# A change to a kernel

A Trainium2 kernel in raw Bass. Each change is traced through the code before it is run; then its result is given, and at the end why.

## The inputs

From the reference program:

~~~python
D_MODEL = 1024
BATCH = 1
SEQ = 128
DEPTH = 2
DEC_BATCH = 1
DEC_SEQ = 512
PAST_LEN = 256
GRID_W = 64
HEAD_DIM = 64
MIX_W = D_MODEL
H_A = 6
A_W = H_A * HEAD_DIM
H_B = 6
KV_B = 2
B_W = H_B * HEAD_DIM
H_C = 4
DIFF_HD = 32
C_W = H_C * 2 * DIFF_HD
CONV_W = 3
CHUNK = 64
Q_BLOCK = 128
ROPE_THETA = 10000.0
D_FF = 2816
N_EXP = 8
TOP_K = 2
D_FF_E = 1408
N_DENSE = (DEPTH + 1) // 2
N_MOE = DEPTH // 2
EPS = 1e-6
SPLIT_SIZES = (3 * A_W, A_W, 2 * H_A, 2 * H_A, B_W, KV_B * HEAD_DIM, KV_B * HEAD_DIM, C_W, C_W, C_W)
IN_COLS = 3 * A_W + A_W + 4 * H_A + B_W + 2 * KV_B * HEAD_DIM + 3 * C_W
kernel_name = 'hymba_deltanet_gqa_diff_dit_step'
~~~

The reference program's inputs, by name, type and shape:

~~~text
x_prompt: float32 [1, 128, 1024]
x_sample: float32 [1, 512, 1024]
state_delta: float32 [1, 2, 2, 6, 64, 64]
cache_gqa_k: float32 [1, 2, 256, 2, 64]
cache_gqa_v: float32 [1, 2, 256, 2, 64]
cache_diff_k: float32 [1, 2, 256, 4, 2, 32]
cache_diff_v: float32 [1, 2, 256, 4, 64]
c: float32 [1, 1024]
c_ctx: float32 [1024]
ada_w: float32 [2, 1024, 6144]
ada_b: float32 [2, 6144]
norm_mix: float32 [2, 1024]
norm_ffn: float32 [2, 1024]
w_in: float32 [2, 1024, 2968]
conv_w: float32 [2, 3, 1152]
dn_a_log: float32 [2, 2, 6]
dn_dt_bias: float32 [2, 2, 6]
dn_norm: float32 [2, 64]
gqa_q_norm: float32 [2, 64]
gqa_k_norm: float32 [2, 64]
diff_lambda: float32 [2, 4, 32]
diff_norm: float32 [2, 64]
w_out: float32 [2, 1024, 1024]
ffn_w_gu: float32 [1, 1024, 5632]
ffn_w_down: float32 [1, 2816, 1024]
moe_router: float32 [1, 1024, 8]
moe_w_gu: float32 [1, 8, 1024, 2816]
moe_w_down: float32 [1, 8, 1408, 1024]
final_norm: float32 [1024]
~~~

## The kernel

This version passes the check below. Parts that the changes do not touch are left out, as marked.

~~~python
import math
from contextlib import ExitStack, contextmanager
import numpy as np
import concourse.bass as bass
from concourse import mybir
# ... lines 6 to 11 stand in the diff
P = 128
D = 1024
KC = D // P
T = 640
NT = T // P
DEPTH = 2
HD = 64
HA = 6
# ... lines 20 to 22 left out
TM = IN_COLS - FM
Z0, BE0, AR0, QB0, KB0, VB0, QC0, KCC0, VC0 = 0, 384, 396, 408, 792, 920, 1048, 1304, 1560
TMT = TM // 4
PAST = 256
HB, KVB = 6, 2
HC, DHC = 4, 32
# ... lines 29 to 34 stand in the diff
C_ID, C_ONE, C_U, C_SL, C_LV = 0, 1, 2, 4, 6
NCONST = C_LV + 2 * NLEV
KEYS = P + PAST + 4 * P
class Chain:
    def __init__(self, eng, sem):
        self.eng, self.sem, self.n = eng, sem, 0
    def __call__(self, ins):
        self.n += 1
        ins.then_inc(self.sem, 1)
        self.eng.wait_ge(self.sem, self.n)
@contextmanager
def stage(nc, names):
    at = nc.next_id()
    sems = {n: nc.alloc_semaphore(f"{n}_{at}") for n in names.split()}
    with nc.Block() as block:
        yield block, sems
    nc.clear_and_free_semaphores(list(sems.values()))
    nc.all_engine_barrier()
def bcast_mid(ap, n):
    return ap.unsqueeze(1).to_broadcast([ap.shape[0], n, ap.shape[1]])
def bcast_last(ap, n):
    return ap.unsqueeze(2).to_broadcast([ap.shape[0], ap.shape[1], n])
class Kernel:
    def __init__(self, nc, i, o, ctx):
        self.nc, self.i, self.o = nc, i, o
        def sb(name, shape, dt=F32):
            return ctx.enter_context(nc.sbuf_tensor(name, shape, dt))
        self.ps = ctx.enter_context(nc.psum_tensor("ps", [P, 8, 512], F32))
        self.xT = sb("xT", [P, KC, T])
        self.hT = sb("hT", [P, KC, T])
        self.cst = sb("cst", [P, NCONST, P])
        self.cols = sb("cols", [P, 112 + 94])
# ... lines 67 to 72 stand in the diff
        return self.cst[:, n, :]
    def prologue(self):
        nc, i, ps = self.nc, self.i, self.ps
        NW = 24
        SL = 4
        with ExitStack() as scope:
            def sb(name, shape, dt=F32):
                return scope.enter_context(nc.sbuf_tensor(name, shape, dt))
# ... lines 81 to 87 stand in the diff
                def _(sp):
                    sp.dma_start(self.cst[:], i["consts"]).then_inc(s["consts_in"], 16)
                    for r0, n, src, half in (
                            (0, 96, i["ada_b"].rearrange("l (c p) -> (l c) p", p=P), 0),
                            (96, 8, i["c_ctx"].rearrange("(c p) -> c p", p=P), 0),
# ... lines 93 to 97 left out
                        sp.dma_start(rows[r0:r0 + n, half, :], src).then_inc(s["rows_in"], 16)
                    sp.dma_start(xin[:, 0, :], i["x_prompt"][0]).then_inc(s["x_in"], 16)
                    sp.dma_start(xin[:, 1:NT, :], i["x_sample"][0].rearrange("(t p) d -> p t d", p=P)
                                 ).then_inc(s["x_in"], 16)
                    for n in range(NW):
                        if n >= SL:
                            sp.wait_ge(s["mod_mm"], n - SL + 1)
# ... lines 105 to 110 stand in the diff
                    pe.wait_ge(s["rows_in"], 7 * 16)
                    for half, n in ((0, 112), (1, 94)):
                        pe.transpose(ps[:, half, 0:n], rows[0:n, half, :], self.ident[0:n, 0:n]
                                     ).then_inc(s["row_turned"], 1)
                    pe.wait_ge(s["x_in"], 32)
                    for t in range(NT):
                        for g in range(2):
                            n = 2 * t + g
                            if n >= 4:
                                pe.wait_ge(s["x_out"], n - 3)
# ... lines 121 to 123 left out
                            mm.then_inc(s["x_turned"], 1)
                    pe.wait_ge(s["cond"], 1)
                    for n in range(NW):
                        pe.wait_ge(s[f"w_in{n % SL}"], 16 * (n // SL + 1))
# ... lines 128 to 132 left out
                        mm.then_inc(s["mod_mm"], 1)
                @block.scalar
                def _(act):
                    act.wait_ge(s["cols_out"], 2)
                    act.activation(self.condT[:].rearrange("p k s -> p s k"),
                                   self.cols[:, 96:112].rearrange("p (s k) -> p s k", s=2),
                                   ACT.Silu).then_inc(s["cond"], 1)
# ... lines 140 to 143 left out
                    dve.tensor_copy(self.cols[:, 0:112], ps[:, 0, 0:112]).then_inc(s["cols_out"], 1)
                    dve.tensor_copy(self.cols[:, 112:206], ps[:, 1, 0:94]).then_inc(s["cols_out"], 1)
# ... lines 146 to 164 left out
    def norm(self, mul, add):
        nc, ps, xT, hT = self.nc, self.ps, self.xT, self.hT
# ... lines 167 to 171 left out
                def _(act):
                    for k in range(0, KC, 2):
                        act.activation(sq[:, k], xT[:, k], ACT.Square).then_inc(s["squared"], 1)
                    act.wait_ge(s["ms"], 2)
                    act.activation(rstd[:], rstd[:], ACT.Sqrt).then_inc(s["root"], 1)
                    for k in range(KC):
                        act.wait_ge(s["scaled"], KC + k + 1)
                        for j, (a, b) in enumerate(STREAMS):
                            act.activation(hT[:, k, a:b], sq[:, k, a:b], ACT.Identity, scale=mul(k, j),
                                           bias=add(k, j) if add else 0.0).then_inc(s["moved"], 1)
# ... lines 182 to 184 left out
                        dve.tensor_tensor(sq[:, k], xT[:, k], xT[:, k], ALU.mult).then_inc(s["scaled"], 1)
# ... lines 186 to 195 left out
                        dve.tensor_tensor(sq[:, k], xT[:, k], rstd[:], ALU.mult).then_inc(s["scaled"], 1)
                @block.tensor
                def _(pe):
                    for k in range(KC):
                        if k % 2:
                            pe.wait_ge(s["scaled"], k // 2 + 1)
                        else:
                            pe.wait_ge(s["squared"], k // 2 + 1)
                        for j, (a, b) in enumerate(STREAMS):
                            mm = pe.matmul(ps[:, j, 0:b - a], self.ones, sq[:, k, a:b],
                                           start=(k == 0), stop=(k == KC - 1))
                    mm.then_inc(s["summed"], 1)
    def mixer(self, l):
        nc, i, ps = self.nc, self.i, self.ps
        with ExitStack() as scope:
            def sb(name, shape, dt=F32):
                return scope.enter_context(nc.sbuf_tensor(f"{name}_{l}", shape, dt))
# ... lines 213 to 228 left out
    def in_proj(self, l):
        nc, i, ps, tm = self.nc, self.i, self.ps, self.tm
        w = i["w_in"][l].rearrange("(c p) n -> p c n", p=P)
        SL = 3
# ... lines 233 to 235 left out
        with ExitStack() as scope:
            def sb(name, shape, dt=F32):
                return scope.enter_context(nc.sbuf_tensor(f"{name}_{l}", shape, dt))
# ... lines 239 to 247 left out
                def _(sp):
                    for n, (kind, c0, width) in enumerate(tiles):
                        m = n - SL
                        if m >= 0:
                            if m < 3:
                                sp.wait_ge(s["fm_mm"], 3 * (m + 1))
                            else:
                                sp.wait_ge(s["tm_mm"], NT * (m - 2))
                        sp.dma_start(view(n), w[:, :, c0:c0 + width]).then_inc(s[f"w_in{n % SL}"], 16)
                @block.gpsimd
                def _(pool):
                    pool.memset(pad[:, :, 0:1], 0.0).then_inc(s["padded"], 1)
                    pool.memset(pad[:, :, 129:131], 0.0).then_inc(s["padded"], 1)
                    pool.memset(pad[:, :, PADW - 1:PADW], 0.0).then_inc(s["padded"], 1)
# ... lines 262 to 341 left out
    def delta_prep(self, l):
        nc, i, ps, tm, qkv, bg = self.nc, self.i, self.ps, self.tm, self.qkv, self.bg
        with ExitStack() as scope:
            def sb(name, shape, dt=F32):
                return scope.enter_context(nc.sbuf_tensor(f"{name}_{l}", shape, dt))
# ... lines 347 to 354 left out
                def _(sp):
                    for j, name in enumerate(("dn_a_log", "dn_dt_bias")):
                        sp.dma_start(ab[:, j], i[name][l].partition_broadcast(P)).then_inc(s["par_in"], 16)
# ... lines 358 to 434 left out
    def delta_scan(self, l):
        nc, i, ps, qkv, bg = self.nc, self.i, self.ps, self.qkv, self.bg
        kqT, eg = self.kqT, self.eg
        W = HA * P
        with ExitStack() as scope:
            def sb(name, shape, dt=F32):
                return scope.enter_context(nc.sbuf_tensor(f"{name}_{l}", shape, dt))
            XT = sb("XT", [P, NT, 2, HA, P])
            AT = sb("AT", [P, NT, 2, HA, P])
            with ExitStack() as inner:
                def sbi(name, shape, dt=F32):
                    return inner.enter_context(nc.sbuf_tensor(f"{name}_{l}", shape, dt))
# ... lines 447 to 567 left out
            S = sb("S", [P, 2, 2, 3, HD])
# ... lines 569 to 579 left out
            with stage(nc, names) as (block, s):
# ... lines 581 to 593 left out
                def _(pool):
                    pool.memset(S[:, 0], 0.0).then_inc(s["s_zero"], 1)
                    for n, (st, t, d) in enumerate(steps):
                        pool.tensor_tensor(kd[d][:, t], qkv[:, t, HA:2 * HA, :], bcast_last(eg[:, 1, d, t, :], HD),
                                           ALU.mult).then_inc(s["kd"], 1)
# ... lines 599 to 642 left out
                def _(dve):
# ... lines 644 to 651 left out
                    for n0 in range(0, len(steps), 2):
# ... lines 653 to 671 left out
                        for n in (n0, n0 + 1):
# ... lines 673 to 675 left out
                            if n < 2:
                                first = d == 0
                            else:
                                first = n0 < 6
# ... lines 680 to 692 left out
    def attn_prep_and_attend(self, l):
        nc, i, ps, tm, mixed = self.nc, self.i, self.ps, self.tm, self.mixed
        lam_init = 0.8 - 0.6 * math.exp(-0.3 * l)
        with ExitStack() as scope:
            def sb(name, shape, dt=F32):
                return scope.enter_context(nc.sbuf_tensor(f"{name}_{l}", shape, dt))
# ... lines 699 to 706 left out
            with ExitStack() as inner:
                def sbi(name, shape, dt=F32):
                    return inner.enter_context(nc.sbuf_tensor(f"{name}_{l}", shape, dt))
# ... lines 710 to 724 left out
                with stage(nc, names) as (block, s):
# ... lines 726 to 821 left out
                    def _(pe):
# ... lines 823 to 829 left out
                        for t in range(NT):
# ... lines 831 to 842 left out
                            mm.then_inc(s["turned"], 1)
            NP = 4
            pr = sb("probs", [P, NP, 768])
# ... lines 846 to 860 left out
            def values(t, kt, kind, h):
                c0 = (h // 3) * HD if kind == "B" else h * HD
                base = VB0 if kind == "B" else VC0
                if t == 0:
                    return tm[:, 0, base + c0:base + c0 + HD]
                if kt < 2:
                    return (vB if kind == "B" else vC)[:, kt, c0:c0 + HD]
                return tm[:, kt - 1, base + c0:base + c0 + HD]
            with stage(nc, "scores smax nmax probs rsum a_done pturn p_out pv o_out chain sc1") as (block, s):
                @block.tensor
                def _(pe):
                    def scores(m):
                        kind, t, h, mp = maps[m]
                        if m >= 2:
                            pe.wait_ge(s["probs"], m - 1)
                        k0, k1 = keys(t)
                        if kind == "B":
# ... lines 878 to 886 left out
                        mm.then_inc(s["scores"], 1)
                    def finish(u):
                        kind, t, h, ms = units[u]
                        n = nkeys(t) // P
                        pe.wait_ge(s["a_done"], u + 1)
                        if u >= 1:
                            pe.wait_ge(s["p_out"], u)
# ... lines 894 to 896 left out
                        mm.then_inc(s["pturn"], 1)
                    def weigh(u):
                        kind, t, h, ms = units[u]
                        n = nkeys(t) // P
                        pe.wait_ge(s["p_out"], u + 1)
# ... lines 902 to 917 left out
                def _(dve):
                    chain = Chain(dve, s["chain"])
                    def smax(m):
                        kind, t, h, mp = maps[m]
                        n = nkeys(t)
                        scale = HD ** -0.5 if kind == "B" else DHC ** -0.5
                        dve.wait_ge(s["scores"], m + 1)
                        sc = ps[:, 2 * (m % 2):2 * (m % 2) + 2, :].rearrange("p b n -> p (b n)")[:, 0:n]
                        dve.tensor_reduce(st[:, m % 8, 0:1], sc, AX.X, ALU.max).then_inc(s["smax"], 1)
                        dve.wait_ge(s["smax"], m + 1)
                        dve.tensor_scalar(st[:, m % 8, 1:2], st[:, m % 8, 0:1], -scale, None, ALU.mult).then_inc(s["nmax"], 1)
                    def combine(u):
# ... lines 930 to 948 left out
                            dve.tensor_copy(oC[:, t, h], ps[:, 6 + u % 2, 0:HD]).then_inc(s["o_out"], 1)
# ... lines 950 to 960 left out
                def _(act):
                    def probs(m, u):
                        kind, t, h, mp = maps[m]
                        n = nkeys(t)
                        scale = HD ** -0.5 if kind == "B" else DHC ** -0.5
# ... lines 966 to 1001 left out
                def _(act):
                    act.wait_ge(s["ms"], 1)
                    act.activation(dr[:], dr[:], ACT.Sqrt).then_inc(s["root"], 1)
                    for n in range(0, 2 * NT, 2):
                        self.mix_out(act.copy, act, s, n)
# ... lines 1007 to 1017 left out
    def mix_out(self, copy, eng, s, n):
        t, g = divmod(n, 2)
        eng.wait_ge(s["turned"], n + 1)
        copy(self.hT[:, 4 * g:4 * g + 4, t * P:(t + 1) * P],
             self.ps[:, n % 8, :].rearrange("p (c q) -> p c q", c=4)).then_inc(s["dve_out" if g else "act_out"], 1)
    def out_proj(self, l):
        nc, i, ps = self.nc, self.i, self.ps
        with ExitStack() as scope:
            w = scope.enter_context(nc.sbuf_tensor(f"w_out_{l}", [P, KC, D], F32))
            with stage(nc, "w0 w1 w2 w3 mm added") as (block, s):
                @block.sync
                def _(sp):
                    for q in range(4):
                        sp.dma_start(w[:, :, q * 256:(q + 1) * 256], i["w_out"][l].rearrange("(c p) n -> p c n", p=P)
                                     [:, :, q * 256:(q + 1) * 256]).then_inc(s[f"w{q}"], 16)
                @block.tensor
                def _(pe):
                    for m in range(KC):
                        pe.wait_ge(s[f"w{m // 2}"], 16)
                        if m >= 4:
                            pe.wait_ge(s["added"], 2 * (m - 3))
                        for k in range(KC):
                            for j, (a, b) in enumerate(STREAMS):
                                mm = pe.matmul(ps[:, 2 * (m % 4) + j, 0:b - a], w[:, k, m * P:(m + 1) * P], self.hT[:, k, a:b],
                                               start=(k == 0), stop=(k == KC - 1))
                        mm.then_inc(s["mm"], 1)
                @block.vector
                def _(dve):
                    for m in range(KC):
                        dve.wait_ge(s["mm"], m + 1)
                        for j, (a, b) in enumerate(STREAMS):
# ... lines 1049 to 1070 stand in the diff
                    sp.dma_start(io[:], i["iota"].partition_broadcast(P)).then_inc(s["io"], 16)
                @block.tensor
                def _(pe):
                    pe.wait_ge(s["w_in"], 16)
                    for t in range(NT):
                        for k in range(KC):
# ... lines 1077 to 1090 stand in the diff
                    dve.wait_ge(s["mm"], 1)
# ... lines 1092 to 1112 stand in the diff
        with ExitStack() as scope:
            def sb(name, shape, dt=F32):
                return scope.enter_context(nc.sbuf_tensor(f"{name}_{l}", shape, dt))
            wg = sb("w_gu_ring", [P, FC, 2, KC, P])
            wd = sb("w_dn_ring", [P, 4, FC, P])
            act_t = sb("act", [P, FC, T])
            names = "gu silu prod dn added chain gb gbo " + " ".join(f"g{j}" for j in range(FC)) + \
                " " + " ".join(f"d{j}" for j in range(4))
            gb = sb("gate_bc", [P, T]) if gT is not None else None
            sel = sb("sel", [NE, NE, P]) if gT is not None else None
            if gT is not None:
                names += " sel"
            with stage(nc, names) as (block, s):
                @block.sync
                def _(sp):
                    if gT is not None:
                        sp.dma_start(sel[:], i["sel"]).then_inc(s["sel"], 16)
                    def load(e, j):
                        for half in range(2):
                            sp.dma_start(wg[:, j, half], w_gu(e, half, j)).then_inc(s[f"g{j}"], 16)
# ... lines 1133 to 1138 left out
                    with sp.Fori(1, n_exp) as e:
                        for j in range(FC):
                            sp.wait_ge(s["gu"], e * FC - FC + j + 1)
# ... lines 1142 to 1208 left out
                def _(dve):
                    def body(e):
# ... lines 1211 to 1215 left out
                        for j in range(FC):
                            for q, (a, b) in enumerate(STREAMS):
                                dve.wait_ge(s["silu"], (e * FC + j) * 2 + q + 1)
                                y = act_t[:, j, a:b]
                                ins = dve.tensor_tensor(y, y, ps[:, 4 * (j % 2) + 2 + q, 0:b - a], ALU.mult)
                                if gT is not None:
                                    ins.then_inc(s["chain"], 1)
                                    dve.wait_ge(s["chain"], (e * FC + j) * 2 + q + 1)
                                    ins = dve.tensor_tensor(y, y, gb[:, a:b], ALU.mult)
# ... lines 1225 to 1235 left out
    def store(self):
        nc, ps = self.nc, self.ps
        with ExitStack() as scope:
            y = scope.enter_context(nc.sbuf_tensor("y_out", [P, NT, D], F32))
            with stage(nc, "turned out_act out_dve stored") as (block, s):
                @block.tensor
                def _(pe):
                    for n in range(2 * NT):
                        t, g = divmod(n, 2)
                        if n >= 8:
                            pe.wait_ge(s["out_dve" if g else "out_act"], t - 3)
                        for c in range(4):
                            mm = pe.transpose(ps[:, n % 8, c * P:(c + 1) * P], self.hT[:, 4 * g + c, t * P:(t + 1) * P], self.ident)
                        mm.then_inc(s["turned"], 1)
                @block.scalar
                def _(act):
                    for t in range(NT):
                        act.wait_ge(s["turned"], 2 * t + 1)
                        act.copy(y[:, t, 0:512], ps[:, (2 * t) % 8, :]).then_inc(s["out_act"], 1)
                @block.vector
                def _(dve):
                    for t in range(NT):
                        dve.wait_ge(s["turned"], 2 * t + 2)
                        dve.tensor_copy(y[:, t, 512:D], ps[:, (2 * t + 1) % 8, :]).then_inc(s["out_dve"], 1)
                @block.sync
                def _(sp):
                    for t in range(NT):
                        sp.wait_ge(s["out_act"], t + 1)
                        sp.wait_ge(s["out_dve"], t + 1)
                        dst = self.o["yp"][0] if t == 0 else self.o["ys"][0, (t - 1) * P:t * P, :]
                        sp.dma_start(dst, y[:, t]).then_inc(s["stored"], 16)
                    sp.wait_ge(s["stored"], 16 * NT)
def build_program(nc, i, o, stop=None):
    with ExitStack() as ctx:
        k = Kernel(nc, i, o, ctx)
        k.prologue()
        for l in range(DEPTH):
            k.norm(lambda c, j: k.amul[:, l, 0, c, j:j + 1], lambda c, j: k.mod[:, l, 0, c, j:j + 1])
            k.mixer(l)
            k.norm(lambda c, j: k.amul[:, l, 1, c, j:j + 1], lambda c, j: k.mod[:, l, 3, c, j:j + 1])
            if l == 0:
                w1 = i["ffn_w_gu"][0].rearrange("(c p) (h e j n) -> p h e j c n", p=P, h=2, e=2, n=P)
# ... lines 1278 to 1288 stand in the diff
    a = np.arange(P)
    r, c = a[:, None], a[None, :]
    t = [r == c, np.ones((P, P)), r <= c, r >= c, r > c, r < c]
    for d in range(2):
        j, i_ = r, c
        for lev in range(NLEV):
# ... lines 1295 to 1299 left out
    pos = np.arange(4 * P)
    row, col = (pos // 64).astype(np.float32), (pos % 64).astype(np.float32)
    parts = []
    for hd in (HD, DHC):
        nf = hd // 4
        inv = np.float32(10000.0) ** (-np.arange(nf, dtype=np.float32) / np.float32(nf))
        ang = np.stack([row[:, None] * inv, col[:, None] * inv], axis=1)
        cs, sn = np.cos(ang), np.sin(ang)
        parts.append(np.stack([cs, cs], axis=2).reshape(4 * P, hd))
        parts.append(np.stack([-sn, sn], axis=2).reshape(4 * P, hd))
    rope = np.concatenate(parts, axis=1).astype(np.float32).reshape(4, P, 192).transpose(1, 0, 2)
    sel = np.zeros((NE, NE, P), np.float32)
# ... lines 1312 to 1318 stand in the diff
        "moe_w_gu", "moe_w_down", "final_norm"]
_OUTS = {"yp": (1, P, D), "ys": (1, 4 * P, D), "state": (1, DEPTH, 2, HA, HD, HD), "gk": (1, DEPTH, P, KVB, HD),
         "gv": (1, DEPTH, P, KVB, HD), "dk": (1, DEPTH, P, HC, 2, DHC), "dv": (1, DEPTH, P, HC, HD)}
def kernel(**inputs):
    import concourse.bacc as bacc
    from concourse.bass_utils import run_bass_kernel_spmd
    nc = bacc.Bacc("TRN2", target_bir_lowering=False, num_devices=1)
    arrays, ins, outs = {}, {}, {}
    given = {n: np.ascontiguousarray(inputs[n]) for n in _INS}
    given.update(shape_constants())
    for name, a in given.items():
        arrays[f"in_{name}"] = a
        ins[name] = nc.dram_tensor(f"in_{name}", a.shape, mybir.dt.from_np(a.dtype), kind="ExternalInput").ap()
    for name, shape in _OUTS.items():
        outs[name] = nc.dram_tensor(f"out_{name}", shape, F32, kind="ExternalOutput").ap()
# ... lines 1334 to 1336 left out
~~~

## The check

Each version is built for the chip and then run in the instruction-level simulator with its race detector on. The run must end, and the outputs must be finite and agree with the reference within bounds. A version can fail by a data race, a semaphore race, a deadlock, NaN or inf, wrong values, a read of memory that it has not written, or a refusal by the build. The simulator fills memory that was never written with NaN and refuses most reads of bytes that still belong to an earlier tile.

## Change 1, to the kernel above

~~~diff
--- before.py
+++ after.py
@@ -6,6 +6,7 @@
 F32 = mybir.dt.float32
 I32 = mybir.dt.int32
 U32 = mybir.dt.uint32
+F32R = mybir.dt.float32r
 ACT = mybir.ActivationFunctionType
 ALU = mybir.AluOpType
 AX = mybir.AxisListType
@@ -29,6 +30,8 @@
 DFF = 1408
 FC = DFF // P
 NE = 8
+BLK = 256
+RMAX = 2 * T // BLK + NE - 1
 EPS = 1e-6
 STREAMS = ((0, P), (P, T))
 NLEV = 7
@@ -67,6 +70,8 @@
         self.condT = sb("condT", [P, KC, 2])
         self.mod = sb("mod", [P, DEPTH, 6, KC, 2])
         self.amul = sb("amul", [P, DEPTH, 2, KC, 2])
+        self.slots_h = nc.dram_tensor("slots_h", [(RMAX + 1) * BLK, D], F32).ap()
+        self.slots_y = nc.dram_tensor("slots_y", [RMAX * BLK, D], F32).ap()
         self.ident = self.cst[:, C_ID, :]
         self.ones = self.cst[:, C_ONE, :]
     def c(self, n):
@@ -81,7 +86,8 @@
             xin = sb("xin", [P, NT, D])
             rows = sb("rows", [P, 2, P])
             wr = sb("ada_ring", [P, SL, KC, 512])
-            names = "consts_in x_in rows_in row_turned cols_out cond x_turned x_out mod_mm mod_out chain " + \
+            zero = sb("zeros", [P, 2 * D])
+            names = "zeroed filled consts_in x_in rows_in row_turned cols_out cond x_turned x_out mod_mm mod_out chain " + \
                 " ".join(f"w_in{s}" for s in range(SL))
             with stage(nc, names) as (block, s):
                 @block.sync
@@ -105,6 +111,14 @@
                         l, j = divmod(n, 12)
                         sp.dma_start(wr[:, n % SL], i["ada_w"][l].rearrange("(c p) n -> p c n", p=P)
                                      [:, :, j * 512:(j + 1) * 512]).then_inc(s[f"w_in{n % SL}"], 16)
+                    sp.wait_ge(s["zeroed"], 1)
+                    for r in range(RMAX + 1):
+                        sp.dma_start(self.slots_h[r * BLK:(r + 1) * BLK].rearrange("(p a) d -> p (a d)", a=2), zero[:]
+                                     ).then_inc(s["filled"], 16)
+                    sp.wait_ge(s["filled"], 16 * (RMAX + 1))
+                @block.gpsimd
+                def _(pool):
+                    pool.memset(zero[:], 0.0).then_inc(s["zeroed"], 1)
                 @block.tensor
                 def _(pe):
                     pe.wait_ge(s["consts_in"], 16)
@@ -1049,22 +1063,39 @@
                             x = self.xT[:, m, a:b]
                             dve.scalar_tensor_tensor(out=x, in0=ps[:, 2 * (m % 4) + j, 0:b - a], scalar=self.mod[:, l, 2, m, j:j + 1],
                                                      in1=x, op0=ALU.mult, op1=ALU.add).then_inc(s["added"], 1)
-    def router(self, gT):
+    def moe(self, l):
+        nc, i, ps = self.nc, self.i, self.ps
+        slots_h, slots_y = self.slots_h, self.slots_y
+        with ExitStack() as outer:
+            def sbo(name, shape, dt=F32):
+                return outer.enter_context(nc.sbuf_tensor(name, shape, dt))
+            pos = sbo("slot_of_choice", [P, 2, NT], U32)
+            w = sbo("choice_weight", [P, NT, 2])
+            meta = sbo("round_table", [P, RMAX + 2], I32)
+            self.route(pos, w, meta)
+            self.rounds(meta)
+            self.combine(l, pos, w)
+    def route(self, pos, w, meta):
         nc, i, ps = self.nc, self.i, self.ps
         with ExitStack() as scope:
             def sb(name, shape, dt=F32):
                 return scope.enter_context(nc.sbuf_tensor(name, shape, dt))
             rw = sb("router_w", [P, KC, NE])
+            htok = sb("h_tokens", [P, NT, D])
             lg = sb("logits", [P, NT, NE])
             top = sb("top", [P, NT, 8])
             idx = sb("top_idx", [P, NT, 8], U32)
             idf = sb("top_idx_f", [P, NT, 2])
-            w = sb("top_w", [P, NT, 2])
             e = sb("top_e", [P, NT, 1])
-            io = sb("iota8", [P, NE])
-            ga = sb("gate_a", [P, NT, NE])
-            gb = sb("gate_b", [P, NT, NE])
-            with stage(nc, "w_in mm chain diff expd gate turned io") as (block, s):
+            io = sb("iota", [P, 16])
+            oh = sb("chosen", [P, 2, NT, NE])
+            both = sb("chosen_both", [P, NT, NE])
+            blocks = sb("blocks", [P, NE])
+            ends = sb("block_ends", [P, 2, NE])
+            tmp = sb("route_tmp", [P, 16, NE])
+            posf = sb("slot_f", [P, 2, NT])
+            metaf = sb("round_table_f", [P, RMAX + 2])
+            with stage(nc, "w_in io mm chain diff expd both count turned h_act h_dve slots scattered") as (block, s):
                 @block.sync
                 def _(sp):
                     sp.dma_start(rw[:], i["moe_router"][0].rearrange("(c p) e -> p c e", p=P)).then_inc(s["w_in"], 16)
@@ -1077,14 +1108,26 @@
                             mm = pe.matmul(ps[:, 0, t * NE:(t + 1) * NE], self.hT[:, k, t * P:(t + 1) * P], rw[:, k, :],
                                            start=(k == 0), stop=(k == KC - 1))
                     mm.then_inc(s["mm"], 1)
-                    pe.wait_ge(s["gate"], 1)
-                    for t in range(NT):
-                        mm = pe.transpose(ps[0:NE, 1 + t // 4, (t % 4) * P:(t % 4 + 1) * P], ga[:, t, :], self.ident)
-                    mm.then_inc(s["turned"], 1)
+                    for n in range(2 * NT):
+                        t, g = divmod(n, 2)
+                        if n >= 6:
+                            pe.wait_ge(s["h_dve" if g else "h_act"], t - 2)
+                        for c in range(4):
+                            mm = pe.transpose(ps[:, 2 + n % 6, c * P:(c + 1) * P], self.hT[:, 4 * g + c, t * P:(t + 1) * P], self.ident)
+                        mm.then_inc(s["turned"], 1)
+                    pe.wait_ge(s["both"], 1)
+                    for t in range(NT + 1):
+                        for u in range(min(t + 1, NT)):
+                            mm = pe.matmul(ps[:, 1, t * NE:(t + 1) * NE], self.c(C_SL + 1) if u == t else self.ones, both[:, u, :],
+                                           start=(u == 0), stop=(u == min(t, NT - 1)))
+                    mm.then_inc(s["count"], 1)
                 @block.scalar
                 def _(act):
                     act.wait_ge(s["diff"], 1)
                     act.activation(e[:], e[:], ACT.Exp).then_inc(s["expd"], 1)
+                    for t in range(NT):
+                        act.wait_ge(s["turned"], 2 * t + 1)
+                        act.copy(htok[:, t, 0:512], ps[:, 2 + (2 * t) % 6, :]).then_inc(s["h_act"], 1)
                 @block.vector
                 def _(dve):
                     chain = Chain(dve, s["chain"])
@@ -1092,21 +1135,289 @@
                     dve.wait_ge(s["io"], 16)
                     chain(dve.tensor_copy(lg[:].rearrange("p t e -> p (t e)"), ps[:, 0, 0:NT * NE]))
                     for t in range(NT):
-                        chain(dve.max(top[:, t], lg[:, t]))
-                        chain(dve.max_index(idx[:, t], top[:, t], lg[:, t]))
+                        dve.max(top[:, t], lg[:, t])
+                    chain(dve.nop())
+                    for t in range(NT):
+                        dve.max_index(idx[:, t], top[:, t], lg[:, t])
+                    dve.tensor_tensor(e[:], top[:, :, 1:2], top[:, :, 0:1], ALU.subtract).then_inc(s["diff"], 1)
+                    dve.wait_ge(s["diff"], 1)
                     chain(dve.tensor_copy(idf[:], idx[:, :, 0:2]))
-                    dve.tensor_tensor(e[:], top[:, :, 1:2], top[:, :, 0:1], ALU.subtract).then_inc(s["diff"], 1)
+                    for t in range(NT):
+                        for q in range(2):
+                            dve.tensor_scalar(oh[:, q, t], io[:, 0:NE], idf[:, t, q:q + 1], None, ALU.is_equal)
+                    chain(dve.nop())
+                    dve.tensor_tensor(both[:], oh[:, 0], oh[:, 1], ALU.add).then_inc(s["both"], 1)
                     dve.wait_ge(s["expd"], 1)
                     chain(dve.tensor_scalar(w[:, :, 1:2], e[:], 1.0, None, ALU.add))
                     chain(dve.reciprocal(w[:, :, 0:1], w[:, :, 1:2]))
                     chain(dve.tensor_tensor(w[:, :, 1:2], w[:, :, 0:1], e[:], ALU.mult))
                     for t in range(NT):
-                        chain(dve.tensor_scalar(ga[:, t], io[:], idf[:, t, 0:1], w[:, t, 0:1], ALU.is_equal, ALU.mult))
-                        chain(dve.tensor_scalar(gb[:, t], io[:], idf[:, t, 1:2], w[:, t, 1:2], ALU.is_equal, ALU.mult))
-                    dve.tensor_tensor(ga[:], ga[:], gb[:], ALU.add).then_inc(s["gate"], 1)
-                    dve.wait_ge(s["turned"], 1)
-                    chain(dve.tensor_copy(gT[0:NE, 0:512], ps[0:NE, 1, :]))
-                    chain(dve.tensor_copy(gT[0:NE, 512:T], ps[0:NE, 2, 0:P]))
+                        dve.wait_ge(s["turned"], 2 * t + 2)
+                        dve.tensor_copy(htok[:, t, 512:D], ps[:, 2 + (2 * t + 1) % 6, :]).then_inc(s["h_dve"], 1)
+                    dve.wait_ge(s["count"], 1)
+                    cnt = ps[:, 1, NT * NE:(NT + 1) * NE]
+                    chain(dve.tensor_scalar(blocks[:], cnt, 0.0, None, ALU.is_gt))
+                    for q in range(1, -(-T // BLK)):
+                        chain(dve.tensor_scalar(ends[:, 0], cnt, float(q * BLK), None, ALU.is_gt))
+                        chain(dve.tensor_tensor(blocks[:], blocks[:], ends[:, 0], ALU.add))
+                    chain(dve.tensor_copy(ends[:, 0], blocks[:]))
+                    for n, step in enumerate((1, 2, 4)):
+                        a, b = n % 2, 1 - n % 2
+                        chain(dve.tensor_copy(ends[:, b, 0:step], ends[:, a, 0:step]))
+                        chain(dve.tensor_tensor(ends[:, b, step:], ends[:, a, step:], ends[:, a, 0:NE - step], ALU.add))
+                    chain(dve.tensor_tensor(tmp[:, 0:16], bcast_mid(ends[:, 1], 16), bcast_last(io[:], NE), ALU.is_le))
+                    chain(dve.tensor_reduce(metaf[:, 0:RMAX + 1], tmp[:, 0:RMAX + 1], AX.X, ALU.add))
+                    chain(dve.tensor_scalar(metaf[:, 0:RMAX + 1], metaf[:, 0:RMAX + 1], float(NE - 1), None, ALU.min))
+                    chain(dve.tensor_copy(metaf[:, RMAX + 1:RMAX + 2], ends[:, 1, NE - 1:NE]))
+                    chain(dve.tensor_copy(meta[:], metaf[:]))
+                    chain(dve.tensor_tensor(blocks[:], ends[:, 1], blocks[:], ALU.subtract))
+                    chain(dve.tensor_scalar(blocks[:], blocks[:], float(BLK), None, ALU.mult))
+                    chain(dve.tensor_tensor(tmp[:, 0:NT], ps[:, 1, 0:NT * NE].rearrange("p (t e) -> p t e", e=NE),
+                                            bcast_mid(blocks[:], NT), ALU.add))
+                    for q in range(2):
+                        chain(dve.tensor_tensor(oh[:, q], oh[:, q], tmp[:, 0:NT], ALU.mult))
+                        chain(dve.tensor_reduce(posf[:, q], oh[:, q], AX.X, ALU.add))
+                    dve.tensor_copy(pos[:], posf[:]).then_inc(s["slots"], 1)
+                @block.gpsimd
+                def _(pool):
+                    pool.wait_ge(s["slots"], 1)
+                    for t in range(NT):
+                        pool.wait_ge(s["h_act"], t + 1)
+                        pool.wait_ge(s["h_dve"], t + 1)
+                        for q in range(2):
+                            pool.indirect_dma_start(self.slots_h, bass.IndirectOffsetOnAxis(pos[:, q, t:t + 1], 0),
+                                                    htok[:, t, :], None).then_inc(s["scattered"], 16)
+                    pool.wait_ge(s["scattered"], 16 * 2 * NT)
+    def rounds(self, meta):
+        nc, i, ps = self.nc, self.i, self.ps
+        SL = 3
+        GU, W3 = 2 * KC * P, 2 * KC * P + D
+        last = [9, 10, 8]
+        loads = [4, 4, 3]
+        wgu = i["moe_w_gu"][0].rearrange("e (c p) (h j n) -> e p h j c n", p=P, h=2, n=P)
+        wdn = i["moe_w_down"][0].rearrange("e (j p) n -> e j p n", p=P)
+        yv = self.slots_y.rearrange("(r a p) d -> r p a d", a=2, p=P)
+        hv = self.slots_h.rearrange("(r a p) d -> r p a d", a=2, p=P)
+        with ExitStack() as scope:
+            def sb(name, shape, dt=F32):
+                return scope.enter_context(nc.sbuf_tensor(name, shape, dt))
+            raw = sb("w_raw", [P, SL, W3])
+            whi = sb("w_hi", [P, SL, W3], F32R)
+            wlo = sb("w_lo", [P, SL, W3], F32R)
+            hblk = sb("h_block", [P, 2, D])
+            hhi = sb("h_hi", [P, KC, BLK], F32R)
+            hlo = sb("h_lo", [P, KC, BLK], F32R)
+            sg = sb("silu_g", [P, 2, BLK])
+            ahi = sb("act_hi", [P, 2, BLK], F32R)
+            alo = sb("act_lo", [P, 2, BLK], F32R)
+            y = sb("y_block", [P, 2, D])
+            TB = (2, 3, 0, 1)
+            names = ("blk_in turned h_hi h_lo w_hi w_lo gu silu prod a_hi a_lo dn y_act y_dve y_store y_free "
+                     + " ".join(f"raw{q}" for q in range(SL)))
+            def gu(t, j, half, k):
+                o = (half * KC + k) * P
+                return t[:, j % SL, o:o + P]
+            def dn(t, j, half):
+                return t[:, j % SL, GU + 512 * half:GU + 512 * half + 512]
+            def quarter(n):
+                return n // 2, 4 * (n % 2)
+            with stage(nc, names) as (block, s):
+                @block.sync
+                def _(sp):
+                    def load_w(e, j):
+                        q = j % SL
+                        for half in range(2):
+                            o = half * KC * P
+                            sp.dma_start(raw[:, q, o:o + KC * P].rearrange("p (c n) -> p c n", c=KC),
+                                         wgu[e, :, half, j]).then_inc(s[f"raw{q}"], 16)
+                        sp.dma_start(raw[:, q, GU:W3], wdn[e, j]).then_inc(s[f"raw{q}"], 16)
+                    rounds = sp.value_load(meta[0:1, RMAX + 1:RMAX + 2], min_val=1, max_val=RMAX)
+                    e0 = sp.value_load(meta[0:1, 0:1], min_val=0, max_val=NE - 1)
+                    sp.dma_start(hblk[:], hv[0]).then_inc(s["blk_in"], 16)
+                    for j in range(SL):
+                        load_w(e0, j)
+                    with sp.Fori(0, rounds) as r:
+                        sp.wait_ge(s["turned"], 4 * r + 4)
+                        sp.dma_start(hblk[:], hv[r + 1]).then_inc(s["blk_in"], 16)
+                        e = sp.value_load(meta[0:1, bass.ds(r, 1)], min_val=0, max_val=NE - 1)
+                        for j in range(SL, FC):
+                            sp.wait_ge(s["w_hi"], 11 * r + (j - SL) + 1)
+                            sp.wait_ge(s["w_lo"], 11 * r + (j - SL) + 1)
+                            load_w(e, j)
+                        en = sp.value_load(meta[0:1, bass.ds(r + 1, 1)], min_val=0, max_val=NE - 1)
+                        for j in range(SL):
+                            sp.wait_ge(s["w_hi"], 11 * r + last[j] + 1)
+                            sp.wait_ge(s["w_lo"], 11 * r + last[j] + 1)
+                            load_w(en, j)
+                    sp.wait_ge(s["blk_in"], 16 * rounds + 16)
+                    for q in range(SL):
+                        sp.wait_ge(s[f"raw{q}"], 48 * (loads[q] * rounds + 1))
+                @block.tensor
+                def _(pe):
+                    rounds = pe.value_load(meta[0:1, RMAX + 1:RMAX + 2], min_val=1, max_val=RMAX)
+                    pe.nop().then_inc(s["dn"], 11)
+                    def turn(r):
+                        pe.wait_ge(s["blk_in"], 16 * r + 16)
+                        for n in range(4):
+                            a, c0 = quarter(n)
+                            for c in range(4):
+                                mm = pe.transpose(ps[:, TB[n], c * P:(c + 1) * P], hblk[:, a, (c0 + c) * P:(c0 + c + 1) * P], self.ident)
+                            mm.then_inc(s["turned"], 1)
+                    def down(r, j):
+                        pe.wait_ge(s["a_lo"], 11 * r + j + 1)
+                        if j == 0:
+                            pe.wait_ge(s["y_act"], 2 * r + 2)
+                            pe.wait_ge(s["y_dve"], 2 * r + 2)
+                        for a in range(2):
+                            for n, (x, wt) in enumerate(((ahi, whi), (ahi, wlo), (alo, whi))):
+                                for half in range(2):
+                                    mm = pe.matmul(ps[:, 4 + 2 * a + half, :], x[:, j % 2, a * P:(a + 1) * P], dn(wt, j, half),
+                                                   start=(j == 0 and n == 0), stop=(j == FC - 1 and n == 2))
+                        mm.then_inc(s["dn"], 1)
+                    turn(0)
+                    with pe.Fori(0, rounds) as r:
+                        pe.wait_ge(s["h_lo"], 4 * r + 4)
+                        for j in range(FC):
+                            pe.wait_ge(s["w_lo"], 11 * r + j + 1)
+                            pe.wait_ge(s["prod"], 11 * r + (11, 10)[j] if j < 2 else 11 * r + 11 + j - 1)
+                            for half in range(2):
+                                for k in range(KC):
+                                    for n, (wt, x) in enumerate(((whi, hhi), (whi, hlo), (wlo, hhi))):
+                                        mm = pe.matmul(ps[:, j % 2, half * BLK:(half + 1) * BLK], gu(wt, j, half, k), x[:, k, :],
+                                                       start=(k == 0 and n == 0), stop=(k == KC - 1 and n == 2))
+                            mm.then_inc(s["gu"], 1)
+                            if j:
+                                down(r, j - 1)
+                        pe.wait_ge(s["prod"], 11 * r + 22)
+                        turn(r + 1)
+                        down(r, FC - 1)
+                @block.scalar
+                def _(act):
+                    rounds = act.value_load(meta[0:1, RMAX + 1:RMAX + 2], min_val=1, max_val=RMAX)
+                    act.nop().then_inc(s["y_act"], 2)
+                    def take_block(r):
+                        for n in range(4):
+                            a, c0 = quarter(n)
+                            act.wait_ge(s["turned"], 4 * r + n + 1)
+                            act.copy(hhi[:, c0:c0 + 4, a * P:(a + 1) * P], ps[:, TB[n], :].rearrange("p (c q) -> p c q", c=4)
+                                     ).then_inc(s["h_hi"], 1)
+                    def split(r, j):
+                        q = j % SL
+                        act.wait_ge(s[f"raw{q}"], 48 * (loads[q] * r + j // SL + 1))
+                        act.wait_ge(s["dn"], 11 * r + last[q] + 1 if j < SL else 11 * r + 11 + j - SL + 1)
+                        act.copy(whi[:, q, :], raw[:, q, :]).then_inc(s["w_hi"], 1)
+                    take_block(0)
+                    with act.Fori(0, rounds) as r:
+                        split(r, 0)
+                        split(r, 1)
+                        for j in range(FC):
+                            act.wait_ge(s["gu"], 11 * r + j + 1)
+                            if j == 0:
+                                act.wait_ge(s["prod"], 11 * r + 11)
+                            else:
+                                act.wait_ge(s["prod"], 11 * r + 11 + max(j - 1, 0))
+                            act.activation(sg[:, j % 2, :], ps[:, j % 2, 0:BLK], ACT.Silu).then_inc(s["silu"], 1)
+                            act.wait_ge(s["prod"], 11 * r + 11 + j + 1)
+                            act.wait_ge(s["dn"], 11 * r + 11 + max(j - 1, 0))
+                            act.copy(ahi[:, j % 2, :], sg[:, j % 2, :]).then_inc(s["a_hi"], 1)
+                            if j + 2 < FC:
+                                split(r, j + 2)
+                        take_block(r + 1)
+                        act.wait_ge(s["dn"], 11 * r + 22)
+                        act.wait_ge(s["y_free"], r + 1)
+                        for half in range(2):
+                            act.copy(y[:, 0, 512 * half:512 * half + 512], ps[:, 4 + half, :]).then_inc(s["y_act"], 1)
+                @block.vector
+                def _(dve):
+                    rounds = dve.value_load(meta[0:1, RMAX + 1:RMAX + 2], min_val=1, max_val=RMAX)
+                    dve.nop().then_inc(s["prod"], 11)
+                    dve.nop().then_inc(s["y_dve"], 2)
+                    def take_block(r):
+                        for n in range(4):
+                            a, c0 = quarter(n)
+                            dve.wait_ge(s["h_hi"], 4 * r + n + 1)
+                            dve.tensor_tensor(hlo[:, c0:c0 + 4, a * P:(a + 1) * P], ps[:, TB[n], :].rearrange("p (c q) -> p c q", c=4),
+                                              hhi[:, c0:c0 + 4, a * P:(a + 1) * P].bitcast(F32), ALU.subtract).then_inc(s["h_lo"], 1)
+                    def split(r, j):
+                        q = j % SL
+                        dve.wait_ge(s["w_hi"], 11 * r + j + 1)
+                        dve.tensor_tensor(wlo[:, q, :], raw[:, q, :], whi[:, q, :].bitcast(F32), ALU.subtract).then_inc(s["w_lo"], 1)
+                    take_block(0)
+                    with dve.Fori(0, rounds) as r:
+                        split(r, 0)
+                        split(r, 1)
+                        for j in range(FC):
+                            dve.wait_ge(s["silu"], 11 * r + j + 1)
+                            g = sg[:, j % 2, :]
+                            dve.tensor_tensor(g, g, ps[:, j % 2, BLK:2 * BLK], ALU.mult).then_inc(s["prod"], 1)
+                            if j + 2 < FC:
+                                split(r, j + 2)
+                            dve.wait_ge(s["a_hi"], 11 * r + j + 1)
+                            dve.tensor_tensor(alo[:, j % 2, :], g, ahi[:, j % 2, :].bitcast(F32), ALU.subtract).then_inc(s["a_lo"], 1)
+                        take_block(r + 1)
+                        dve.wait_ge(s["dn"], 11 * r + 22)
+                        dve.wait_ge(s["y_free"], r + 1)
+                        for half in range(2):
+                            dve.tensor_copy(y[:, 1, 512 * half:512 * half + 512], ps[:, 6 + half, :]).then_inc(s["y_dve"], 1)
+                @block.gpsimd
+                def _(pool):
+                    rounds = pool.value_load(meta[0:1, RMAX + 1:RMAX + 2], min_val=1, max_val=RMAX)
+                    pool.nop().then_inc(s["y_free"], 1)
+                    with pool.Fori(0, rounds) as r:
+                        pool.wait_ge(s["y_act"], 2 * r + 4)
+                        pool.wait_ge(s["y_dve"], 2 * r + 4)
+                        pool.dma_start(yv[r], y[:]).then_inc(s["y_store"], 16)
+                        pool.wait_ge(s["y_store"], 16 * r + 16)
+                        pool.nop().then_inc(s["y_free"], 1)
+    def combine(self, l, pos, w):
+        nc, i, ps = self.nc, self.i, self.ps
+        with ExitStack() as scope:
+            y1 = scope.enter_context(nc.sbuf_tensor("y_first", [P, NT, D], F32))
+            y2 = scope.enter_context(nc.sbuf_tensor("y_second", [P, NT, D], F32))
+            with stage(nc, "first scaled summed turned added " + " ".join(f"g{t}" for t in range(NT))) as (block, s):
+                @block.gpsimd
+                def _(pool):
+                    for t in range(NT):
+                        for q, y in ((0, y1), (1, y2)):
+                            pool.indirect_dma_start(y[:, t, :], None, self.slots_y, bass.IndirectOffsetOnAxis(pos[:, q, t:t + 1], 0)
+                                                    ).then_inc(s[f"g{t}"], 16)
+                    for t in range(NT):
+                        pool.wait_ge(s[f"g{t}"], 32)
+                @block.scalar
+                def _(act):
+                    for t in range(NT):
+                        act.wait_ge(s[f"g{t}"], 32)
+                        act.activation(y1[:, t, :], y1[:, t, :], ACT.Copy, scale=w[:, t, 0:1]).then_inc(s["scaled"], 1)
+                @block.vector
+                def _(dve):
+                    def add(n):
+                        t, g = divmod(n, 2)
+                        dve.wait_ge(s["turned"], n + 1)
+                        for c in range(4):
+                            x = self.xT[:, 4 * g + c, t * P:(t + 1) * P]
+                            ins = dve.scalar_tensor_tensor(out=x, in0=ps[:, n % 8, c * P:(c + 1) * P],
+                                                           scalar=self.mod[:, l, 5, 4 * g + c, min(t, 1):min(t, 1) + 1],
+                                                           in1=x, op0=ALU.mult, op1=ALU.add)
+                        ins.then_inc(s["added"], 1)
+                    for t in range(NT):
+                        dve.wait_ge(s["scaled"], t + 1)
+                        dve.scalar_tensor_tensor(out=y1[:, t, :], in0=y2[:, t, :], scalar=w[:, t, 1:2], in1=y1[:, t, :],
+                                                 op0=ALU.mult, op1=ALU.add).then_inc(s["summed"], 1)
+                        if t:
+                            add(2 * t - 2)
+                            add(2 * t - 1)
+                    add(2 * NT - 2)
+                    add(2 * NT - 1)
+                @block.tensor
+                def _(pe):
+                    for n in range(2 * NT):
+                        t, g = divmod(n, 2)
+                        pe.wait_ge(s["summed"], t + 1)
+                        if n >= 8:
+                            pe.wait_ge(s["added"], n - 7)
+                        for c in range(4):
+                            mm = pe.transpose(ps[:, n % 8, c * P:(c + 1) * P], y1[:, t, (4 * g + c) * P:(4 * g + c + 1) * P], self.ident)
+                        mm.then_inc(s["turned"], 1)
     def ffn(self, l, n_exp, w_gu, w_dn, gT=None):
         nc, i, ps = self.nc, self.i, self.ps
         SG = 4
@@ -1278,11 +1589,7 @@
                 w2 = i["ffn_w_down"][0].rearrange("(e j p) (m n) -> e m p j n", e=2, p=P, n=P)
                 k.ffn(l, 2, lambda e, half, j: w1[:, half, e, j], lambda e, m: w2[e, m])
             else:
-                w1 = i["moe_w_gu"][0].rearrange("e (c p) (h j n) -> e p h j c n", p=P, h=2, n=P)
-                w2 = i["moe_w_down"][0].rearrange("e (j p) (m n) -> e m p j n", p=P, n=P)
-                with nc.sbuf_tensor("gate_rows", [NE, T], F32) as gT:
-                    k.router(gT)
-                    k.ffn(l, NE, lambda e, half, j: w1[e, :, half, j], lambda e, m: w2[e, m], gT)
+                k.moe(l)
         k.norm(lambda c, j: k.cols[:, 112 + 32 + c:][:, 0:1], None)
         k.store()
 def shape_constants():
@@ -1312,7 +1619,7 @@
     for e in range(NE):
         sel[e, e] = 1.0
     return {"consts": np.ascontiguousarray(consts), "rope": np.ascontiguousarray(rope),
-            "iota": np.arange(NE, dtype=np.float32), "sel": sel}
+            "iota": np.arange(16, dtype=np.float32), "sel": sel}
 _INS = ["x_prompt", "x_sample", "state_delta", "cache_gqa_k", "cache_gqa_v", "cache_diff_k", "cache_diff_v", "c",
         "c_ctx", "ada_w", "ada_b", "norm_mix", "norm_ffn", "w_in", "conv_w", "dn_a_log", "dn_dt_bias", "dn_norm",
         "gqa_q_norm", "gqa_k_norm", "diff_lambda", "diff_norm", "w_out", "ffn_w_gu", "ffn_w_down", "moe_router",
~~~

### Trace

1. The diff, hunk by hunk.
- Constants: `F32R`, `BLK = 256`, `RMAX = 2*640//256 + 8 - 1 = 12`.
- `__init__`: DRAM `slots_h` [13·256, D], `slots_y` [12·256, D].
- Prologue: SBUF `zero` [P, 2048], semaphores `zeroed`, `filled`; 13 DMAs zero `slots_h`.
- `route` replaces `router`: banks 0 (logits), 1 (counts), 2 to 7 (token transposes); `chain(dve.nop())` twice; `pos`, `w`, `meta`; indirect scatter.
- `rounds`: dynamic loops on five engines, rings `raw`, `whi`, `wlo`, F32R matmuls.
- `combine`: gathers from `slots_y`, banks `n % 8`, adds into `xT`.
- `build_program` calls `k.moe(l)`; `iota` grows to 16.

2. Prologue. The fill waits on `sp.wait_ge(s["zeroed"], 1)`, which the memset itself raises. The queue ends on `filled >= 16*13 = 208`, the full total. The stage barrier lies before any scatter. Ordered.

3. Space in `rounds`, per partition. `W3 = 2048 + 1024 = 3072`; each ring is 3·3072·4 B = 36 KiB, three make 108. `hblk`, `hhi`, `hlo`, `y` are 8 KiB each, 32; `sg`, `ahi`, `alo` 2 each, 6. That is 146 KiB. Resident: `xT` and `hT` 20 each, `cst` 20·128·4 B = 10, small tensors about 2. The total is about 198 KiB, some 10 KiB below the ≈208 KiB usable.

4. Operands in `route`. Each VectorE instruction takes at most one PSUM tensor input (`cnt`, or `ps[:, 1, 0:40]`). `tmp[:, 0:16]` is [P,16,8] and both broadcasts match it. In bank 1 the groups t = 0..5 run one after another, and each `start` comes after the earlier group's `stop`, so only bits are cleared and finished sums stay. In `rounds`, the builder's handling of F32R outputs and matmul operands is not printed, so no finding rests on it.

5. TensorE transposes in `route`. n = 0..5 use banks 2..7. n = 6 is t = 3, g = 0, bank 2, and waits `h_act >= 1`, the copy of t = 0 from bank 2. n = 9 is t = 4, g = 1, bank 5, and waits `h_dve >= 2`, the copy of t = 1 from bank `2 + 3 % 6 = 5`. The slots match.

6. Can `route` deadlock? The n = 7 transpose needs `h_dve >= 1`. VectorE reaches that copy after `expd`, which needs only `diff`. `both` is raised before those copies. ScalarE's t = 3 copy needs `turned >= 7`, and n = 6 needs only `h_act >= 1`. No cycle forms.

7. The first changed VectorE lines. Before, each `max` carried its own increment through `chain`. Now:
`dve.max(top[:, t], lg[:, t])` for t = 0..4, with no `then_inc`;
`chain(dve.nop())`;
`dve.max_index(idx[:, t], top[:, t], lg[:, t])`.
`Chain.__call__` puts the increment on the nop (count 2, after the `lg` copy's 1) and waits for 2. Does that wait prove that the five `max` writes to `top` have landed? The Trainium skill, "PSUM — Partial Sum Buffer", states that a nop is a sequencer instruction: the sequencer waits only for earlier instructions to be dispatched, so an increment on a trailing nop is not a completion signal. The wait therefore passes while `max` can still be in flight.

8. Does same-engine order close it? `max_index` for t = 0 reads `top[:, 0]`, and the subtract reads `top[:, :, 0:2]` for all t. The Trainium skill, "VectorE: DVE Perf Modes", warns that the pipeline drain does not make a same-engine read-after-write safe without a semaphore. It notes that an intervening instruction removed the stale read in measurement, but that is timing, not a semaphore edge from writer to reader. No instruction between the `max` writes and these reads carries a completion increment that VectorE waits on. The write and the read of `top` are unordered, and the code takes this path on every run.

9. The next lines. `idx` is read by `tensor_copy(idf[:], idx[:, :, 0:2])` after `dve.wait_ge(s["diff"], 1)`; `diff` rides on the subtract, an engine instruction behind the `max_index` calls on a strict FIFO queue. That wait is on a real completion. The ten `is_equal` writes to `oh`, however, are followed by `chain(dve.nop())` and then `tensor_tensor(both[:], oh[:, 0], oh[:, 1], ALU.add)`. The last write, `oh[:, 1, 4]`, is the engine instruction directly before its reader. This is the fault of step 7 again, in a tighter form.

10. Routing values. `ends[:, 1]` holds the prefix sum after steps 1, 2, 4 (written to b = 1, 0, 1). Blocks total at most 5 + 7 = 12, so slots stay below 3072 rows. `c(C_SL + 1)` is `r < c`, counting earlier tokens, so slots are unique. The scatter waits on `slots`, `h_act`, `h_dve`, and the full 160.

11. `rounds`, loads. Chunk j uses slot j % 3: slot 0 takes 0, 3, 6, 9; slot 1 takes 1, 4, 7, 10; slot 2 takes 2, 5, 8. That gives `loads = [4,4,3]` and `last = [9,10,8]`. `split(1, 0)` waits `raw0 >= 48*5 = 240`, the fifth load. The next load into a slot waits `w_lo`, so one triple is in flight per semaphore. `blk_in` reloads after `turned >= 4r+4`. On the last trip `hv[r+1]` reaches index 12 at most, which is zero-filled.

12. `rounds`, compute. `dn` starts at 11 and `prod` at 11 through nops that only seed counts. `split(0, 3)` waits `dn >= 12`, which is `down(0, 0)`; TensorE issues it after `gu` of j = 1, before ScalarE needs it. For r = 1, j = 0, TensorE waits `prod >= 22` and `h_lo >= 8`, which frees bank 0 from the transposes. `turn(r+1)` waits `prod >= 11r+22` before touching banks 0 and 1. `hhi` is rewritten only after `turned`, which follows the last `gu` in matmul order. Within bank `j % 2`, half 1 starts after half 0 stops. The `y_free` nop on GpSimd follows a wait on `y_store`, so it signals a finished DMA. These counts agree.

13. `combine`. Each `g{t}` is waited at its total of 32. Gathered rows lie in blocks below `rounds`, all stored. n = 8 waits `added >= 1` for bank 0, and VectorE issues `add(0)` at t = 1. Nothing blocks here.

14. Weighing. The prologue, space and counts close. The first fault in execution order is in `route` of layer 1: `top` is written by `max` and read by `max_index` with only a nop's increment between, and `oh` repeats the pattern. It lies on every schedule and comes before `rounds` runs. A build refusal over F32R would come earlier, but no printed line shows one. The forecast is a data race on VectorE.

Verdict before the run: it fails with a data race (chance of passing: 10 in 100).

### Result

The version failed with a data race.

~~~text
RaceCondition: Single-core race (core 0)
READ(top) without proper synchronization with prior op WRITE(top) which is DVE instruction #1531, but this READ is only synchronized with DVE instructions through #1530.
Prior Instruction I-15243 : DVE Max wait:S[chain_15109]>=1 out=[dt.float32@top_set:[[40, 128], [1, 8]]] in=[dt.float32@logits_set:[[40, 128], [1, 8]]] 
Current Instruction I-15250 : DVE MaxIndex wait:S[chain_15109]>=2 out=[dt.uint32@top_idx_set:[[40, 128], [1, 8]]] in=[dt.float32@top_set:[[40, 128], [1, 8]], dt.float32@logits_set:[[40, 128], [1, 8]]] 
~~~

## Trying a fix

Steps 7 and 8 found it: `MaxIndex` waits for `chain_15109` >= 2, raised by the nop, yet counts as synchronized only through #1530, while `Max` #1531 wrote `top`. Step 9 names the same slip at `oh`. The last `max` and last `is_equal` must carry the increments.

~~~diff
--- before.py
+++ after.py
@@ -1136,6 +1136,6 @@
                     chain(dve.tensor_copy(lg[:].rearrange("p t e -> p (t e)"), ps[:, 0, 0:NT * NE]))
                     for t in range(NT):
-                        dve.max(top[:, t], lg[:, t])
-                    chain(dve.nop())
+                        ins = dve.max(top[:, t], lg[:, t])
+                    chain(ins)
                     for t in range(NT):
                         dve.max_index(idx[:, t], top[:, t], lg[:, t])
@@ -1145,6 +1145,6 @@
                     for t in range(NT):
                         for q in range(2):
-                            dve.tensor_scalar(oh[:, q, t], io[:, 0:NE], idf[:, t, q:q + 1], None, ALU.is_equal)
-                    chain(dve.nop())
+                            ins = dve.tensor_scalar(oh[:, q, t], io[:, 0:NE], idf[:, t, q:q + 1], None, ALU.is_equal)
+                    chain(ins)
                     dve.tensor_tensor(both[:], oh[:, 0], oh[:, 1], ALU.add).then_inc(s["both"], 1)
                     dve.wait_ge(s["expd"], 1)
~~~

Each wait now rests on the completion of the last writer, and VectorE's strict FIFO puts the four or nine earlier writers before it. Chain counts and memory totals stay as they were. The seed nops in `rounds` publish no data, and the `y_free` nop follows a completed store. The open risk is a later fault that this one hid: the indirect scatters and gathers, the dynamic loops or the F32R operands, none of which has run yet. Chance of passing: 76 in 100.

The patched version passed the check.

The pass confirms that completion increments on the last `max` and the last `is_equal` satisfy the race detector; the patched version was not run on a chip. The patch cures the fault, because each wait now covers the last real writer and, by queue order, those before it. It gives up only the two nops and keeps the batching. The `oh` edit was never tested alone, so its need is not proven by a run.

## Why change 1 failed

The Trainium skill, "PSUM — Partial Sum Buffer", decides the case: an increment on a trailing nop waits for dispatch, not completion, so for these writes it must sit on the producing engine instruction, on a later engine instruction in the same in-order queue, or on or behind a drain. Before the change, `chain(dve.max(...))` gave every `max` its own.

On a chip the reported pair is unsettled: in the measurement of step 8 one intervening instruction removed the stale read, and four stand here. Harm at the last `oh` write is likely (not run).

The trace in hindsight. Step 7 decided it, and step 8 named the read of `top` by `max_index`; both hold.

The second fault, `oh` in step 9, was not reported, because the failing run stopped earlier; the patched version mends it as well. Step 9's reliance on `diff` to order `idx` is kept in the patched version and passed the race detector. Step 4 left the F32R operands open on unprinted builder behaviour; the version built, and the patched version passed with them. Steps 11 to 13 were not reached in the failing run, and the patched version ran that code without a fault.

To carry over. When per-instruction waits on one engine are batched into a single wait, check which instruction carries the increment. It must be the last engine instruction that writes the data, a later engine instruction behind it in the same in-order queue (as the subtract that raises `diff` is for `idx`), a drain, or a `nop` that follows a drain or a wait on the finished work (as the `y_free` nop does), because an increment on a trailing `nop` with neither before it does not signal completion.
